# A change to a kernel

A Trainium2 kernel in raw Bass. Each change is traced through the code before it is run; then its result is given, and at the end why.

## The inputs

From the reference program:

~~~python
D_MODEL = 1024
BATCH = 1
SEQ = 512
DEPTH = 1
MIX_WIDTH = D_MODEL
N_BRANCH = 3
CONV_A_K = 3
CONF_K = 31
CHUNK = 128
SGU_HEADS = 8
SGU_HEAD_DIM = MIX_WIDTH // SGU_HEADS
D_FF = 4 * D_MODEL
EPS = 1e-6
IN_COLS = 3 * MIX_WIDTH + 2 * MIX_WIDTH + 2 * MIX_WIDTH + N_BRANCH * D_MODEL
SPLITS = tuple(int(s) for s in np.cumsum([MIX_WIDTH] * 7 + [D_MODEL] * 2))
kernel_name = "hybrid_conv_sgu_gated_block"
_drawn_inputs = setup_inputs
def setup_inputs(seed: int = 0) -> dict:
    key = jax.random.key(seed)
    ks = jax.random.split(key, 24)
    n = jax.random.normal
    f32 = jnp.float32
    def gain(k, shape):
        return 1.0 + 0.05 * n(k, shape, f32)
    return {
        "x": n(ks[0], (BATCH, SEQ, D_MODEL), f32),
        "norm_mix_pre": gain(ks[1], (DEPTH, D_MODEL)),
        "norm_mix_post": gain(ks[2], (DEPTH, D_MODEL)),
        "norm_ffn_pre": gain(ks[3], (DEPTH, D_MODEL)),
        "norm_ffn_post": gain(ks[4], (DEPTH, D_MODEL)),
        "w_in": n(ks[5], (DEPTH, D_MODEL, IN_COLS), f32) * D_MODEL ** -0.5,
        "conv_a_w": n(ks[6], (DEPTH, CONV_A_K, MIX_WIDTH), f32) * CONV_A_K ** -0.5,
        "conf_dw_w": n(ks[7], (DEPTH, CONF_K, MIX_WIDTH), f32) * CONF_K ** -0.5,
        "conf_dw_b": 0.02 * n(ks[8], (DEPTH, MIX_WIDTH), f32),
        "conf_ln_g": gain(ks[9], (DEPTH, MIX_WIDTH)),
        "conf_ln_b": 0.02 * n(ks[10], (DEPTH, MIX_WIDTH), f32),
        "sgu_ln_g": gain(ks[11], (DEPTH, MIX_WIDTH)),
        "sgu_ln_b": 0.02 * n(ks[12], (DEPTH, MIX_WIDTH), f32),
        "sgu_ws": n(ks[13], (DEPTH, SGU_HEADS, CHUNK, CHUNK), f32) * CHUNK ** -0.5,
        "sgu_b": 1.0 + 0.1 * n(ks[14], (DEPTH, SGU_HEADS, CHUNK), f32),
        "w_branch": n(ks[15], (DEPTH, N_BRANCH, MIX_WIDTH, D_MODEL), f32) * MIX_WIDTH ** -0.5,
        "w_out": n(ks[16], (DEPTH, D_MODEL, D_MODEL), f32) * D_MODEL ** -0.5,
        "w_ff1": n(ks[17], (DEPTH, D_MODEL, D_FF), f32) * D_MODEL ** -0.5,
        "w_ff2": n(ks[18], (DEPTH, D_FF, D_MODEL), f32) * D_FF ** -0.5,
    }
def setup_inputs(seed=0):
    import zlib
    import numpy as np
    out = dict(_drawn_inputs(seed))
    spreads = {}
    factors = {'conf_dw_b': 4.471,
     'conf_ln_g': 2.931,
     'conf_ln_b': 8.0,
     'sgu_ln_g': 4.687,
     'sgu_ln_b': 8.0}
    for name, (base, spread) in spreads.items():
        noise = np.random.default_rng([zlib.crc32(name.encode()), seed]).standard_normal(out[name].shape)
        drawn = base * np.exp(spread * noise) if base else spread * noise
        out[name] = __import__('jax').numpy.asarray(drawn.astype(out[name].dtype))
    for name, factor in factors.items():
        out[name] = (out[name] * factor).astype(out[name].dtype)
    return out
~~~

## The kernel

This version passes the check below. Parts that the changes do not touch are left out, as marked.

~~~python
from contextlib import ExitStack
import concourse.bass as bass
from concourse import mybir
F32 = mybir.dt.float32
F32R = mybir.dt.float32r
ALU = mybir.AluOpType
ACT = mybir.ActivationFunctionType
P = 128
D = 1024
SEQ = 512
KT = D // P
CH = SEQ // P
# ... lines 13 to 16 left out
QUARTERS = 4
# ... lines 18 to 20 left out
RING = 4
RAW = 2
WARM = 9
FIRST = 1 + 2 * P
X_LOADS = ((0,), (1,), (2, 3), (4, 5), (6, 7))
SUMSQ_BEFORE = {0: (0, 1), 1: (2, 3)}
NORMED_BEHIND = {3: (0, 1, 2, 3), 4: (4, 5, 6, 7)}
COL_A = 0
COL_CONF = COL_A + CONV_A
COL_CONF_B = COL_CONF + CONF_K
COL_LN_G = COL_CONF_B + 1
# ... lines 32 to 34 left out
COLS = COL_SGU_B + 1
ROW_MIX_POST, ROW_FFN_PRE, ROW_FFN_POST = range(3)
U_V = 0
# ... lines 38 to 48 stand in the diff
BLOCK_UNITS = KT
SET_OF = {1: "11", 2: "12", 4: "22", 5: "22-21", 3: "21+12-11-22", 6: "21-22-11", 7: "11-21"}
X_DONE = {"11": 4, "12": 4, "22": 7, "22-21": 8, "21+12-11-22": 9, "21-22-11": 10, "11-21": 11}
H_ORDER = ("22", "22-21", "11", "12", "21+12-11-22", "21-22-11", "11-21")
H_SLOT = {"22": 4, "22-21": 0, "11-21": 0, "11": 1, "21-22-11": 1, "12": 2, "21+12-11-22": 3}
PLAIN = {1: (0, 0), 2: (1, 0), 3: (1, 1)}
ADDED = {6: (1, 1), 4: (1, 0)}
MADE = (5, 7)
MADE_OF = {5: ((0, 0), (0, 1)), 7: ((1, 1), (0, 1))}
MADE_UNITS = 2 * len(MADE)
SUM_BYTES = 8192
MATRICES = 2 * QUARTERS
# ... lines 61 to 74 left out
    _, f, product, h = piece_of(u)
# ... lines 76 to 78 left out
def ff_loads(u):
    many = sum(is_loaded(v) for v in earlier_in_slot(u)) + 1
    return 16 * (U_FF // RAW + many if ff_slot(u) < RAW else many)
def sums_in_slot(u):
    return 16 * (sum(by_dma(v) for v in earlier_in_slot(u)) + 1)
def block_at(f, block):
    k_half, n_half = block
# ... lines 86 to 92 stand in the diff
    return 6 if product == 2 else up_bank(q, product)
ON_TOP_OF = {6: 1, 7: 6, 4: 7, 3: 5}
ADDS = {1: (1, 0, 1), 2: (1, 0, 1), 5: (0, 1, -1), 3: (1, 1, -1), 6: (1, 1, -1), 7: (0, 1, -1), 4: (0, 0, 1)}
# ... lines 96 to 117 left out
class Count:
    def __init__(self, first, i=None, per=0):
        self.first, self.i, self.per = first, i, per
    def plus(self, n):
        return Count(self.first + n, self.i, self.per)
    def times(self, n, more=0):
        here = n * self.first + more
        return here if self.i is None else self.i * (n * self.per) + here
    @property
    def ring(self):
        return self.first % RING
    @property
    def raw(self):
        return self.first % RAW
    def loads(self):
        here = 16 * (self.first // RAW + 1)
# ... lines 134 to 140 stand in the diff
        def sb(name, shape, dt=F32):
            place[name] = -(-nc.sbuf_base // 32) * 32
            return ctx.enter_context(nc.sbuf_tensor(name, shape, dt))
        def over(name, shape, first, skip=0, dt=F32):
            return nc.alloc_sbuf_tensor_at(name, shape, dt, offset=place[first] + 4 * skip)
        def sem(name):
            return ctx.enter_context(nc.semaphore(name))
        raw = sb("raw", [P, RAW, D])
        w_hi = sb("w_hi", [P, RING, D], F32R)
        w_lo = sb("w_lo", [P, RING, D], F32R)
        b_hi = sb("b_hi", [P, KT, SEQ], F32R)
        b_lo = sb("b_lo", [P, KT, SEQ], F32R)
        a_hi = sb("a_hi", [P, KT, SEQ], F32R)
        a_lo = sb("a_lo", [P, KT, SEQ], F32R)
        c_hi = sb("c_hi", [P, KT, SEQ], F32R)
        c_lo = sb("c_lo", [P, KT, SEQ], F32R)
        wide = sb("wide", [P, CH * D])
        by_token = wide[:, :].rearrange("p (c n) -> p c n", c=CH)
        merged = wide[:, :].rearrange("p (k t) -> p k t", k=KT)
        glu = sb("glu", [P, KT, PAD + SEQ])
        glu_flat = glu[:, :, :].rearrange("p k t -> p (k t)")
        row = [glu_flat[:, n * D:(n + 1) * D] for n in range(3)]
        weighted = glu_flat[:, 3 * D:4 * D]
        nrm = glu_flat[:, 0:KT * SEQ].rearrange("p (k t) -> p k t", k=KT)
        xt_all = glu_flat[:, 0:KT * (SEQ + 1)].rearrange("p (k t) -> p k t", k=KT)
        xt = xt_all[:, :, 1:]
        conf_flat = sb("conf", [P, KT * SEQ])
        conf = conf_flat[:, :].rearrange("p (k t) -> p k t", k=KT)
# ... lines 169 to 176 left out
        y_a = sb("y_a", [P, SEQ])
# ... lines 178 to 193 left out
        ps = ctx.enter_context(nc.psum_tensor("ps", [P, 8, 512], F32))
# ... lines 195 to 202 left out
        def set_over(name, first, skip=0, many=4):
            return over(name, [P, many, CH, HALF_T], first, skip * D, dt=F32R)
# ... lines 205 to 209 left out
        for n, name in enumerate(("11", "12", "22", "11-21")):
            xs_hi[name], xs_lo[name] = x_plain_hi[:, n], x_plain_lo[:, n]
        for n, name in enumerate(("22-21", "21-22-11", "21+12-11-22")):
            xs_hi[name], xs_lo[name] = x_diff_hi[:, n], x_diff_lo[:, n]
        hs_hi, hs_lo = {}, {}
        for name, n in H_SLOT.items():
# ... lines 216 to 221 stand in the diff
        h_of = {"22": plain("h22", "duo"), "21": plain("h21", "y_a"), "11": plain("h11", "conf", 0),
                "12": plain("h12", "conf", 1)}
        back = over("back", [P, CH, D], "b_hi")
        end = over("end", [P, 4, D], "b_lo")
        end_row = end[:, 0, :]
# ... lines 227 to 232 stand in the diff
        x_again = sem("x_again")
        table_ready = sem("table_ready")
        first_loaded = sem("first_loaded")
# ... lines 236 to 245 left out
        rows_again = sem("rows_again")
# ... lines 247 to 249 left out
        w_lo_ready = sem("w_lo_ready")
        unit_done = sem("unit_done")
# ... lines 252 to 289 left out
        gated = sem("gated")
        merged_ready = sem("merged_ready")
        merged_hi = sem("merged_hi")
        merged_lo = sem("merged_lo")
# ... lines 294 to 307 left out
        y_c_lo = sem("y_c_lo")
# ... lines 309 to 336 left out
        block = ctx.enter_context(nc.Block())
        @block.sync
        def _(sp):
            def load(unit, slot):
                sp.dma_start(raw[:, slot, :], units_d[unit]).then_inc(raw_loaded[slot], 16)
            def x_load(c):
                sp.dma_start(resid[:, c, :], x_d[c * P:(c + 1) * P, :]).then_inc(x_loaded[c], 16)
            def xt_load(n):
                ks = X_LOADS[n]
# ... lines 346 to 352 left out
            for u in range(RAW, 3 * RAW):
                sp.wait_ge(w_lo_ready, u - RAW + 1)
                load(u, u % RAW)
                if u == RAW:
                    xt_load(4)
                elif u < 2 * RAW + 1:
                    for c in range(CH // 2):
                        x_load(CH // 2 * (u - RAW - 1) + c)
# ... lines 361 to 370 stand in the diff
                    slot = ff_slot(u)
                    if earlier_in_slot(u):
                        sp.wait_ge(w_lo_ready, earlier_in_slot(u)[-1] + 1)
                    elif slot < 2:
                        sp.wait_ge(w_lo_ready, u - RAW + 1)
                    elif slot < 4:
                        sp.wait_ge(spatial_done, KT)
                        sp.wait_ge(a_step, 3 * KT)
# ... lines 379 to 385 stand in the diff
                        sp.wait_ge(mixed_kept[CH - 2 + h], 16)
                        sp.wait_ge(sumsq_ready, 4 * CH)
                    if product in MADE:
                        src = made_d[(2 * q + f) * MADE_UNITS + 2 * MADE.index(product) + h]
                    else:
                        src = units_d[block_of(u, PLAIN[product])]
                    sp.dma_start(slots[slot], src).then_inc(raw_loaded[slot], 16)
            ff_load(0, UP, 1)
            ff_load(0, UP, 2)
            for product in MADE:
                sp.wait_ge(made[product], 16 * MATRICES)
# ... lines 397 to 436 left out
        def _(pool):
# ... lines 438 to 446 left out
            def inverse_rms(n, column, second=None):
                nonlocal steps
                pool.wait_ge(sumsq_ready, max(column, second or 0) + 1)
                other = 0.0 if second is None else sumsq[:, second:second + 1]
# ... lines 451 to 458 left out
            def load_spatial(j, slot):
                pool.dma_start(ws_raw[:, slot, :], ws_d[j]).then_inc(spatial_loaded[slot], 16)
                pool.dma_start(bs_row[:, slot, :],
                               bs_d[j:j + 1, :].to_broadcast([P, P])).then_inc(spatial_loaded[slot], 16)
            def load_sums(j, slot):
                pool.dma_start(sum_row[:, slot, :],
                               col_sums_d[j:j + 1, :].to_broadcast([P, P])).then_inc(spatial_loaded[slot], 16)
            def second_block(m, product):
# ... lines 467 to 476 stand in the diff
                                        compare_op=ALU.is_ge, fill=0.0, base=0, pattern=[[1, P]],
                                        channel_multiplier=-1).then_inc(ws_masked, 1)
# ... lines 479 to 487 left out
            nc.gpsimd.tensor_scalar(v_rstd[:, 0, :], mv[:, :, 1], 1.0, EPS, ALU.mult,
                                    ALU.add).then_inc(v_rstd_ready, 1)
# ... lines 490 to 492 left out
            for j in range(KT):
                if j >= 2:
                    pool.wait_ge(s_step, 3 * (j - 1))
                    load_spatial(j, j % 2)
                    load_sums(j, j % 2)
# ... lines 498 to 507 stand in the diff
                    nc.gpsimd.tensor_copy(u_act[:, :], conf[:, j, :]).then_inc(chan_sum, 1)
                else:
                    pool.wait_ge(chan_sum, j)
                    nc.gpsimd.tensor_tensor(u_act[:, :], u_act[:, :], conf[:, j, :],
                                            ALU.add).then_inc(chan_sum, 1)
            for j in range(1, KT):
# ... lines 514 to 516 left out
                nc.gpsimd.tensor_tensor(nrm[:, 0, :], nrm[:, 0, :], nrm[:, j, :],
                                        ALU.add).then_inc(sq_sum, 1)
# ... lines 519 to 521 left out
            def add_block(q, f, product, halves=(0, 1)):
                for h in halves:
                    u = ff_unit(q, f, product, h)
                    slot = ff_slot(u)
# ... lines 526 to 542 left out
        def _(act):
            def copy_hi(dst, src, scale=1.0):
                return nc.scalar.activation(dst, src, ACT.Copy, scale=scale)
            def split_hi(u, into=None, free=True):
                act.wait_ge(raw_loaded[u.raw], u.loads())
                if free and u.first >= RING:
                    act.wait_ge(unit_done, u.times(1, 1 - RING))
                copy_hi(w_hi[:, u.ring, :] if into is None else into,
                        raw[:, u.raw, :]).then_inc(w_hi_ready, 1)
# ... lines 552 to 561 left out
            def after(u):
                act.wait_ge(unit_done, u.times(1, 1))
# ... lines 564 to 571 left out
            def gain_hi(n):
                act.wait_ge(xt_loaded[n], 16)
                for k in X_LOADS[n]:
                    nc.scalar.activation(c_hi[:, k, :], xt[:, k, :], ACT.Copy,
                                         scale=xt_all[:, k, 0:1]).then_inc(gained_hi, 1)
            act.wait_ge(first_loaded, 16)
            nc.scalar.activation(c_hi[:, 0, 0:2 * P], xt[:, 0, 0:2 * P], ACT.Copy,
                                 scale=xt_all[:, 0, 0:1]).then_inc(first_hi, 1)
            act.wait_ge(xt_loaded[0], 16)
            nc.scalar.activation(c_hi[:, 0, 2 * P:], xt[:, 0, 2 * P:], ACT.Copy,
                                 scale=xt_all[:, 0, 0:1]).then_inc(gained_hi, 1)
            act.wait_ge(raw_loaded[0], 16)
            copy_hi(w_hi[:, 0, HALF:], raw[:, 0, HALF:]).then_inc(w_hi_ready, 1)
            gain_hi(1)
            for n in range(1, CH):
                gain_hi(n + 1)
                split_hi(Count(n))
            def xn_hi(ks):
# ... lines 590 to 595 stand in the diff
                for c in SUMSQ_BEFORE.get(n, ()):
                    act.wait_ge(x_loaded[c], 16)
                    if c == 0:
# ... lines 599 to 603 left out
                if n == CH - 2:
                    act.wait_ge(rstd_spread, 1)
                    nc.scalar.activation(row_rstd[:, :], ps[:, 2 * CH - 1, :], ACT.Copy).then_inc(row_rstd_ready, 1)
                split_hi(u.plus(RING))
                if n == 2 * CH - 2:
                    act.wait_ge(ws_turned, 1)
                    nc.scalar.activation(sum_by_head, ps[0:KT, CH - 1, 0:P], ACT.Copy).then_inc(sums_copied, 1)
# ... lines 611 to 613 left out
                if n % CH == CH - 1:
                    half = n // CH
                    for c in range(CH):
                        act.wait_ge(rstd_ready, c + 1)
                        nc.scalar.activation(by_token[:, c, half * HALF:(half + 1) * HALF],
# ... lines 619 to 625 stand in the diff
                              ).then_inc(first_copied[f], 16)
            def mix_tile(u, j, b):
                tile = j.times(1)
# ... lines 629 to 631 left out
                after(u)
                if j.first:
                    act.wait_ge(glu_ready, j.times(1))
                nc.scalar.activation(th, ps[:, 0, :], ACT.Tanh, scale=0.5).then_inc(th_ready, 1)
# ... lines 636 to 640 left out
                nc.scalar.activation(conf[:, tile, :], glu[:, tile, 0:SEQ], ACT.Identity,
                                     bias=cols[:, tile, COL_CONF_B:COL_CONF_B + 1],
                                     scale=cols[:, tile, COL_CONF:COL_CONF + 1]
# ... lines 644 to 680 left out
            def gate(u, n, b):
                after(u)
                if n.first >= 2:
                    act.wait_ge(gated, n.times(1, -1))
                nc.scalar.activation(duo[:, b, :], ps[:, 2 * b, :], ACT.Tanh,
                                     scale=0.5).then_inc(gate_ready, 1)
                split_hi(u.plus(RING))
            def behind_branch(u):
                after(u.plus(1))
                split_hi(u.plus(1 + RING))
            for b in range(2):
                gate(Count(U_GATE + 2 * b), Count(b), b)
                behind_branch(Count(U_GATE + 2 * b))
            with act.Fori(0, KT // 2 - 1) as i:
                for b in range(2):
# ... lines 696 to 701 stand in the diff
                if j in (2, 3):
                    for t in range(4 * (j - 2), 4 * (j - 1)):
                        act.wait_ge(centred, t + 1)
                        nc.scalar.activation(nrm[:, t, :], conf[:, t, :], ACT.Square).then_inc(squared, 1)
# ... lines 706 to 708 left out
                if j == 4:
                    act.wait_ge(sq_sum, KT - 1)
                    act.wait_ge(stat_done, 1)
                    copy_hi(stat_hi[:, :], nrm[:, 0, :]).then_inc(stat_hi_ready, 1)
                behind_branch(u)
                if j == 0:
                    act.wait_ge(chan_sum, KT)
                    copy_hi(stat_hi[:, :], u_act[:, :]).then_inc(stat_hi_ready, 1)
                for t in SILU_TILES.get(j, ()):
                    act.wait_ge(scaled, t + 1)
                    nc.scalar.activation(nrm[:, t, :], conf[:, t, :], ACT.Identity,
                                         bias=cols[:, t, COL_LN_B:COL_LN_B + 1],
                                         scale=cols[:, t, COL_LN_G:COL_LN_G + 1]).then_inc(affine, 1)
                    act.wait_ge(affine, t + 1)
                    nc.scalar.activation(conf[:, t, :], nrm[:, t, :], ACT.Tanh,
                                         scale=0.5).then_inc(silu_th, 1)
# ... lines 725 to 743 stand in the diff
                for n in units:
                    act.wait_ge(unit_done, U_OUT + n + 1)
                    ff_hi(U_FF + n, free=False)
            def part(c):
                return slice(c % 2 * P, (c % 2 + 1) * P)
            def x_turned(c):
                for g in range(2):
                    act.wait_ge(turned, 2 * c + g + 1)
                    src = ps[:, 2 * c + g, :].rearrange("p (k t) -> p k t", k=CH)
                    if c < 2:
                        name = ("11", "12")[g]
                        dst = x_of[name][:, :, part(c)]
# ... lines 756 to 903 left out
        def _(dve):
            def lo(dst, src, hi, scale=None):
                if scale is None:
                    return nc.vector.tensor_tensor(dst, src, hi, ALU.subtract)
                return nc.vector.scalar_tensor_tensor(out=dst, in0=src, scalar=scale, in1=hi,
                                                      op0=ALU.mult, op1=ALU.subtract)
            def split_lo(u, into=None, hi=None):
                dve.wait_ge(w_hi_ready, u.times(1, 1))
                lo(w_lo[:, u.ring, :] if into is None else into, raw[:, u.raw, :],
                   w_hi[:, u.ring, :] if hi is None else hi).then_inc(w_lo_ready, 1)
# ... lines 914 to 917 left out
            def after(u):
                dve.wait_ge(unit_done, u.times(1, 1))
# ... lines 920 to 941 left out
            for n in range(2 * CH):
# ... lines 943 to 955 left out
                for k in ks:
                    dve.wait_ge(act_hi_ready, k + 1)
                    lo(a_lo[:, k, :], xt[:, k, :], a_hi[:, k, :]).then_inc(act_lo_ready, 1)
# ... lines 959 to 962 left out
            nc.vector.tensor_scalar(taps, taps, 0.5, None, ALU.mult).then_inc(cols_scaled, 1)
            statistics(1)
            dve.wait_ge(bn_ready, 2 * CH)
            for c in range(CH):
                nc.vector.bn_aggr(mv[:, c, :], bn[:, c, :, :]).then_inc(bn_ready, 1)
            dve.wait_ge(v_rstd_ready, 2)
# ... lines 969 to 974 stand in the diff
            def conf_taps(tile, first, many, before):
                for n in range(many):
# ... lines 977 to 979 left out
                    nc.vector.scalar_tensor_tensor(
                        out=conf[:, tile, :], in0=glu[:, tile, k:k + SEQ],
                        scalar=cols[:, tile, COL_CONF + k:COL_CONF + k + 1], in1=conf[:, tile, :],
                        op0=ALU.mult, op1=ALU.add).then_inc(conf_tap, 1)
# ... lines 984 to 1064 left out
            def add_branch(u, n, j, b, first=False):
                after(u.plus(1))
                dve.wait_ge(gate_ready, n.times(1, 1))
                into = merged[:, j.times(1), :] if first else y_a[:, :]
                if not first and n.first > KT:
                    dve.wait_ge(merged_ready, n.times(1, -KT))
                nc.vector.scalar_tensor_tensor(out=into, in0=duo[:, b, :], scalar=1.0,
                                               in1=ps[:, 2 * b + 1, :], op0=ALU.add,
                                               op1=ALU.mult).then_inc(gated, 1)
                if not first:
                    dve.wait_ge(gated, n.times(1, 1))
                    nc.vector.tensor_tensor(merged[:, j.times(1), :], merged[:, j.times(1), :],
                                            y_a[:, :], ALU.add).then_inc(merged_ready, 1)
# ... lines 1078 to 1091 left out
            for j in range(KT):
# ... lines 1093 to 1114 left out
                if j == 0:
                    dve.wait_ge(stat_hi_ready, 1)
                    lo(stat_lo[:, :], u_act[:, :], stat_hi[:, :]).then_inc(stat_lo_ready, 1)
                for t in SILU_TILES.get(j, ()):
                    dve.wait_ge(silu_th, t + 1)
                    nc.vector.scalar_tensor_tensor(out=nrm[:, t, :], in0=conf[:, t, :], scalar=1.0,
                                                   in1=nrm[:, t, :], op0=ALU.add,
                                                   op1=ALU.mult).then_inc(silu, 1)
# ... lines 1123 to 1139 stand in the diff
                return slice(c % 2 * P, (c % 2 + 1) * P)
            def x_lo(name, done, at=slice(0, HALF_T)):
                dve.wait_ge(x_hi_ready, done)
                lo(xs_lo[name][:, :, at], x_of[name][:, :, at], xs_hi[name][:, :, at]).then_inc(x_lo_ready, 1)
            def x_turned(c):
# ... lines 1145 to 1148 left out
                src = ps[:, 2 * c + 1, :].rearrange("p (k t) -> p k t", k=CH)
# ... lines 1150 to 1369 left out
        def _(pe):
# ... lines 1371 to 1377 left out
            def ready(u):
                pe.wait_ge(w_lo_ready, u.times(1, 1))
            def channel_unit(u, hi, low, bank, before_tile=None):
                ready(u)
                for k in range(KT):
                    if before_tile:
                        before_tile(k)
                    w = slice(k * P, (k + 1) * P)
                    mm = products(bank, w_hi[:, u.ring, w], w_lo[:, u.ring, w], hi[:, k, :], low[:, k, :],
                                  k == 0, k == KT - 1)
                mm.then_inc(unit_done, 1)
# ... lines 1389 to 1491 left out
            def pair(u, hi, low, b, whole=None):
                channel_unit(u, a_hi, a_lo, 2 * b)
                if whole is not None:
                    pe.wait_ge(whole, KT)
                channel_unit(u.plus(1), hi, low, 2 * b + 1)
# ... lines 1497 to 1504 left out
            for j in range(KT):
                u = Count(U_GATE + 2 * KT + 2 * j)
                channel_unit(u, a_hi, a_lo, 2 * (j % 2))
                if j == 2:
                    statistic(0)
                pe.wait_ge(y_s_lo, KT)
# ... lines 1511 to 1523 stand in the diff
                        turn(c, c, 2 * c)
            resident_products(U_OUT, c_hi, c_lo, a_hi, a_lo,
                              lambda piece: pe.wait_ge(merged_lo, 2 * piece + 2), turn_between)
            def on(product):
                return product in ON_TOP_OF
            def up_unit(q, product, h, between=None):
# ... lines 1530 to 1532 left out
                for e in range(2):
                    out = ps[:, up_bank(q, product) + h, e * HALF_T:(e + 1) * HALF_T]
                    free = on(product) or e == 1
                    for k in range(CH):
# ... lines 1537 to 1539 left out
                        nc.tensor.matmul(out, w_hi[:, u % RING, w], low[:, k, :], start=False, stop=False,
                                         skip_group_check=free)
# ... lines 1542 to 1594 left out
def kernel(x, norm_mix_pre, norm_mix_post, norm_ffn_pre, norm_ffn_post, w_in, conv_a_w, conf_dw_w,
# ... lines 1596 to 1600 left out
    def channel_units(w):
        return w.reshape(KT, P, -1, P).transpose(2, 1, 0, 3).reshape(-1, P, D)
    def token_units(w):
        return w.reshape(CH, 2, P, 2, HALF).transpose(3, 0, 2, 1, 4).reshape(-1, P, D)
# ... lines 1605 to 1617 stand in the diff
        "x_in": np.asarray(x)[0],
        "xt_in": np.concatenate([np.asarray(norm_mix_pre)[0][:, None], np.asarray(x)[0].T],
                                axis=1).reshape(KT, P, SEQ + 1),
        "units_in": np.concatenate(units),
        "cols_in": by_channel.reshape(COLS, KT, P).transpose(2, 1, 0),
# ... lines 1623 to 1635 left out
~~~

## The check

Each version is built for the chip and then run in the instruction-level simulator with its race detector on. The run must end, and the outputs must be finite and agree with the reference within bounds. A version can fail by a data race, a semaphore race, a deadlock, NaN or inf, wrong values, a read of memory that it has not written, or a refusal by the build. The simulator fills memory that was never written with NaN and refuses most reads of bytes that still belong to an earlier tile.

## Change 1, to the kernel above

~~~diff
--- before.py
+++ after.py
@@ -38,11 +38,18 @@
 U_MIX = U_V + 2 * CH
 PER_TILE = 6
 U_GATE = U_MIX + PER_TILE * KT
-U_OUT = U_GATE + 3 * 2 * KT
+U_G = U_GATE + 4 * KT
+G_UNITS = 14
+U_B = U_G + G_UNITS
+U_OUT = U_B + KT
 U_FF = U_OUT + KT
 HALF_T = SEQ // 2
 UP, DOWN = 0, 1
 ORDER = ((1, 2, 5, 3, 6, 7, 4), (5, 1, 2, 3, 6, 7, 4))
+assert G_UNITS == 2 * len(ORDER[UP])
+D_G = U_G
+D_B = D_G + KT
+D_FF = D_B + 2 * KT
 PER_BLOCK = 2 * len(ORDER[UP])
 PER_QUARTER = 2 * PER_BLOCK
 UNITS = U_FF + QUARTERS * PER_QUARTER
@@ -86,7 +93,19 @@
     return 2 * (2 * k_half + n_half) if f == UP else CH * n_half + 2 * (1 - k_half)
 def block_of(u, block):
     q, f, _, h = piece_of(u)
-    return U_FF + (2 * q + f) * BLOCK_UNITS + block_at(f, block) + h
+    return D_FF + (2 * q + f) * BLOCK_UNITS + block_at(f, block) + h
+G_MADE = (5, 7, 6, 4)
+G_SUMS = MATRICES * MADE_UNITS
+G_FIRST = {5: (0, 0), 7: (1, 1), 6: (1, 1), 4: (1, 0)}
+G_SECOND = {5: (0, 1), 7: (0, 1)}
+G_SOURCE = {6: 5, 4: 6}
+G_SETS = {"22-21": 0, "11-21": 1, "21-22-11": 2, "21+12-11-22": 3}
+def g_unit(product, h):
+    return U_G + 2 * ORDER[UP].index(product) + h
+def g_made(product):
+    return G_SUMS + 2 * G_MADE.index(product)
+def g_block(block):
+    return D_G + block_at(UP, block)
 def up_bank(q, product):
     return 4 if product == 2 else 2 * (q % 2) if product in (1, 6, 7, 4) else 2 - 2 * (q % 2)
 def down_bank(q, product):
@@ -134,7 +153,8 @@
         return here if self.i is None else self.i * (16 * self.per // RAW) + here
 def build(nc, x_d, xt_d, units_d, cols_d, rows_d, ws_d, bs_d, wsr_d, out_d):
     kept_d = nc.dram_tensor("mixed_kept", (SEQ, D), F32, kind="Internal").ap()
-    made_d = nc.dram_tensor("weight_sums", (MATRICES * MADE_UNITS, P, D), F32, kind="Internal").ap()
+    made_d = nc.dram_tensor("weight_sums", (G_SUMS + 2 * len(G_MADE), P, D), F32, kind="Internal").ap()
+    xn_d = nc.dram_tensor("normed_x", (2, P, KT, HALF_T), F32, kind="Internal").ap()
     col_sums_d = nc.dram_tensor("spatial_sums", (KT, P), F32, kind="Internal").ap()
     with ExitStack() as ctx:
         place = {}
@@ -216,6 +236,18 @@
             hs_hi[name], hs_lo[name] = (h_hi[:, n], h_lo[:, n]) if n < 4 else (h22_hi[:, 0], h22_lo[:, 0])
         def plain(name, first, skip=0):
             return over(name, [P, CH, HALF_T], first, skip * D)
+        g_home = nrm
+        g_of = {name: g_home[:, CH * n:CH * (n + 1), HALF_T * t:HALF_T * (t + 1)]
+                for name, (t, n) in {"22": (0, 0), "21": (0, 1), "11": (1, 1), "12": (1, 0)}.items()}
+        xn_raw = {name: plain(f"xn_{name}", "conf", n) for n, name in enumerate(("21", "22", "11", "12"))}
+        xn_diff = {"22-21": xn_raw["22"], "11-21": xn_raw["21"], "21-22-11": xn_raw["11"],
+                   "21+12-11-22": xn_raw["12"]}
+        g_hi, g_lo = set_over("g_hi", "c_hi"), set_over("g_lo", "c_lo")
+        gs_hi = {name: g_hi[:, n] for name, n in G_SETS.items()}
+        gs_lo = {name: g_lo[:, n] for name, n in G_SETS.items()}
+        for name, (t, k) in {"11": (0, 0), "12": (0, 1), "22": (1, 1)}.items():
+            gs_hi[name] = a_hi[:, CH * k:CH * (k + 1), HALF_T * t:HALF_T * (t + 1)]
+            gs_lo[name] = a_lo[:, CH * k:CH * (k + 1), HALF_T * t:HALF_T * (t + 1)]
         x_of = {"11": plain("x11", "b_hi", 3), "12": plain("x12", "b_lo", 3), "21": plain("x21", "y_a"),
                 "22-21": plain("x22_21", "conf"), "21-22-11": plain("x_s2", "c_hi", 0),
                 "21+12-11-22": plain("x_s4", "c_hi", 1), "11-21": plain("x_s3", "c_hi", 2)}
@@ -227,6 +259,15 @@
         last_weighted = {2: end[:, 1, :], 3: end[:, 2, :], 0: end[:, 3, :], 1: over("end_a", [P, D], "a_hi")}
         raw_loaded = [sem(f"raw_loaded{n}") for n in range(SLOTS)]
         first_copied = [sem(f"first_copied{f}") for f in range(2)]
+        g_summed = {product: sem(f"g_summed{product}") for product in G_MADE}
+        xn_stored = sem("xn_stored")
+        xn_loaded = [sem(f"xn_loaded{n}") for n in range(2)]
+        g_diff = sem("g_diff")
+        g_hi_ready = sem("g_hi_ready")
+        g_lo_ready = sem("g_lo_ready")
+        g_kept = sem("g_kept")
+        g_joined = sem("g_joined")
+        g_tanh = sem("g_tanh")
         made = {product: sem(f"made{product}") for product in MADE}
         raw_added = [sem(f"raw_added{n}") for n in range(SLOTS)]
         x_loaded = [sem(f"x_loaded{n}") for n in range(CH)]
@@ -361,10 +402,24 @@
             sp.dma_start(cols[:, :, :], cols_d).then_inc(cols_loaded, 16)
             sp.wait_ge(sumsq_ready, 1)
             sp.dma_start(ws_all, wsr_d).then_inc(ws_all_loaded, 16)
-            with sp.Fori(3, U_FF // RAW) as i:
+            with sp.Fori(3, U_G // RAW) as i:
                 for slot in range(RAW):
                     sp.wait_ge(w_lo_ready, i * RAW + (slot - RAW + 1))
                     load(i * RAW + slot, slot)
+            for product in ORDER[UP]:
+                for h in range(2):
+                    u = g_unit(product, h)
+                    sp.wait_ge(w_lo_ready, u - RAW + 1)
+                    if product in G_MADE:
+                        sp.wait_ge(g_summed[product], 32)
+                        sp.dma_start(raw[:, u % RAW, :], made_d[g_made(product) + h]
+                                     ).then_inc(raw_loaded[u % RAW], 16)
+                    else:
+                        load(g_block(PLAIN[product]) + h, u % RAW)
+            with sp.Fori(U_B // RAW, U_FF // RAW) as i:
+                for slot in range(RAW):
+                    sp.wait_ge(w_lo_ready, i * RAW + (slot - RAW + 1))
+                    load(i * RAW + (slot + D_B - U_B), slot)
             def ff_load(q, f, product, halves=(0, 1)):
                 for h in halves:
                     u = ff_unit(q, f, product, h)
@@ -379,7 +434,7 @@
                         sp.wait_ge(s_step, 3 * KT)
                         sp.wait_ge(stat_done, 2)
                     elif slot < 6:
-                        sp.wait_ge(y_c_lo, KT)
+                        sp.wait_ge(merged_ready, 2 * KT)
                     elif slot < 8:
                         sp.wait_ge(mixed_in, 4 * CH)
                     else:
@@ -467,10 +522,27 @@
                 q, f = divmod(m, 2)
                 pool.wait_ge(first_copied[f], 16 * len(MADE) * (q + 1 if product == 5 else QUARTERS))
                 at = m * MADE_UNITS + 2 * MADE.index(product)
-                source = U_FF + m * BLOCK_UNITS + block_at(f, MADE_OF[product][1])
+                source = D_FF + m * BLOCK_UNITS + block_at(f, MADE_OF[product][1])
                 pool.dma_start(made_d[at:at + 2].rearrange("h p n -> (h p) n"),
                                units_d[source:source + 2].rearrange("h p n -> (h p) n"),
                                accum_op=ALU.add, max_dma_last_dim=SUM_BYTES).then_inc(made[product], 16)
+            def g_sum(product, step):
+                into = made_d[g_made(product):g_made(product) + 2].rearrange("h p n -> (h p) n")
+                if step == 0:
+                    at = g_block(G_FIRST[product])
+                    pool.dma_start(into, units_d[at:at + 2].rearrange("h p n -> (h p) n")
+                                   ).then_inc(g_summed[product], 16)
+                    return
+                pool.wait_ge(g_summed[product], 16)
+                if product in G_SOURCE:
+                    pool.wait_ge(g_summed[G_SOURCE[product]], 32)
+                    at = g_made(G_SOURCE[product])
+                    other = made_d[at:at + 2]
+                else:
+                    at = g_block(G_SECOND[product])
+                    other = units_d[at:at + 2]
+                pool.dma_start(into, other.rearrange("h p n -> (h p) n"), accum_op=ALU.add,
+                               max_dma_last_dim=SUM_BYTES).then_inc(g_summed[product], 16)
             def mask_spatial(slot, loads):
                 pool.wait_ge(spatial_loaded[slot], loads)
                 nc.gpsimd.affine_select(out=ws_raw[:, slot, :], in_=ws_raw[:, slot, :],
@@ -498,10 +570,13 @@
                 mask_spatial(j % 2, 48 * (j // 2 + 1))
                 if j:
                     second_block(j - 1, 5)
+                    g_sum(G_MADE[(j - 1) // 2], (j - 1) % 2)
             second_block(MATRICES - 1, 5)
             for j in range(KT):
                 if j % 2 == 0:
                     second_block(j // 2, 7)
+                elif j == 1:
+                    g_sum(G_MADE[3], 1)
                 pool.wait_ge(conf_tap, KT * (N_OWN + N_NEXT) + N_LATE * (j + 1))
                 if j == 0:
                     pool.wait_ge(s_step, 3 * KT)
@@ -590,6 +665,9 @@
                 for k in ks:
                     act.wait_ge(xn_ready, k + 1)
                     copy_hi(a_hi[:, k, :], xt[:, k, :]).then_inc(act_hi_ready, 1)
+                if ks and ks[-1] == KT - 1:
+                    for t in range(2):
+                        act.dma_start(xn_d[t], xt[:, :, HALF_T * t:HALF_T * (t + 1)]).then_inc(xn_stored, 16)
             for n in range(2 * CH):
                 u = Count(U_V + n)
                 after(u)
@@ -619,7 +697,7 @@
                                              ps[:, half * CH + c, :], ACT.Gelu_apprx_tanh,
                                              scale=rstd[:, c:c + 1]).then_inc(v_ready, 1)
             def copy_first(j, f, product):
-                source = j.times(BLOCK_UNITS, U_FF + block_at(f, MADE_OF[product][0]))
+                source = j.times(BLOCK_UNITS, D_FF + block_at(f, MADE_OF[product][0]))
                 into = j.times(MADE_UNITS, 2 * MADE.index(product))
                 act.dma_start(made_d[bass.ds(into, 2)].rearrange("h p n -> (h p) n"),
                               units_d[bass.ds(source, 2)].rearrange("h p n -> (h p) n")
@@ -696,6 +774,10 @@
                     u = Count(U_GATE + 4 + 2 * b, i, 4)
                     gate(u, Count(2 + b, i, 2), b)
                     behind_branch(u)
+            def load_xn(n):
+                t = 1 - n
+                act.dma_start(conf_flat[:, 2 * D * n:2 * D * (n + 1)], xn_d[t].rearrange("p k t -> p (k t)")
+                              ).then_inc(xn_loaded[n], 16)
             for j in range(KT):
                 u = Count(U_GATE + 2 * KT + 2 * j)
                 gate(u, Count(KT + j), j % 2)
@@ -725,19 +807,78 @@
                 for t in SILU_TILES.get(j, ()):
                     act.wait_ge(silu, t + 1)
                     copy_hi(b_hi[:, t, :], nrm[:, t, :], 0.5).then_inc(y_c_hi, 1)
+                if j == KT - 2:
+                    load_xn(0)
+            load_xn(1)
+            def g_done(product, h):
+                act.wait_ge(unit_done, g_unit(product, h) + 1)
+            def g_behind(product, h):
+                split_hi(Count(g_unit(product, h) + RING))
+            def g_set_hi(name, done):
+                act.wait_ge(g_diff, done)
+                copy_hi(gs_hi[name], xn_diff[name][:, :, :]).then_inc(g_hi_ready, 1)
+            def g_keep(product, name, h=None):
+                bank = up_bank(0, product)
+                if h is None:
+                    dst, src = g_of[name], ps[:, bank:bank + 2, :].rearrange("p b (e t) -> p (b e) t", e=2)
+                else:
+                    dst = g_of[name][:, 2 * h:2 * h + 2, :]
+                    src = ps[:, bank + h, :].rearrange("p (e t) -> p e t", e=2)
+                nc.scalar.activation(dst, src, ACT.Copy).then_inc(g_kept, 1)
+            def g_gate(name, sign):
+                nc.scalar.activation(g_of[name], g_of[name], ACT.Tanh, scale=0.5 * sign).then_inc(g_tanh, 1)
+            g_set_hi("22-21", 1)
+            g_done(1, 0)
+            g_behind(1, 0)
+            g_done(1, 1)
+            g_behind(1, 1)
             act.wait_ge(y_c_lo, KT)
+            g_keep(1, "22")
+            g_done(2, 0)
+            g_behind(2, 0)
+            g_set_hi("21+12-11-22", 4)
+            g_set_hi("21-22-11", 3)
+            g_done(2, 1)
+            g_behind(2, 1)
+            g_set_hi("11-21", 2)
+            for h in range(2):
+                g_done(5, h)
+                g_keep(5, "11", h)
+                g_behind(5, h)
+            g_done(3, 0)
+            g_behind(3, 0)
+            act.wait_ge(g_joined, 1)
+            g_gate("22", 1.0)
+            g_done(3, 1)
+            g_keep(3, "21")
+            g_behind(3, 1)
+            for h in range(2):
+                g_done(6, h)
+                g_behind(6, h)
+            act.wait_ge(g_lo_ready, len(G_SETS))
             act.dma_start(resid[:, :, :], x_d.rearrange("(c p) n -> p c n", p=P)).then_inc(x_again, 16)
-            for n, r in enumerate((ROW_MIX_POST, ROW_FFN_PRE)):
-                act.dma_start(row[n], rows_d[r:r + 1, :].to_broadcast([P, D])).then_inc(rows_again, 16)
-            with act.Fori(0, KT // 2) as i:
-                for b in range(2):
-                    u = Count(U_GATE + 4 * KT + 2 * b, i, 4)
-                    j = Count(b, i, 2)
-                    gate(u, Count(2 * KT + b, i, 2), b)
-                    after(u.plus(1))
-                    act.wait_ge(merged_ready, j.times(1, KT + 1))
-                    copy_hi(c_hi[:, j.times(1), :], merged[:, j.times(1), :], 0.5).then_inc(merged_hi, 1)
-                    split_hi(u.plus(1 + RING))
+            act.wait_ge(g_joined, 3)
+            g_gate("21", -1.0)
+            for h in range(2):
+                g_done(7, h)
+                g_behind(7, h)
+            act.wait_ge(g_joined, 5)
+            g_gate("11", -1.0)
+            for h in range(2):
+                g_done(4, h)
+                g_behind(4, h)
+            bank = up_bank(0, 4)
+            nc.scalar.activation(g_of["12"], ps[:, bank:bank + 2, :].rearrange("p b (e t) -> p (b e) t", e=2),
+                                 ACT.Tanh, scale=0.5).then_inc(g_tanh, 1)
+            for j in range(KT):
+                u = Count(U_B + j)
+                after(u)
+                split_hi(u.plus(RING))
+                act.wait_ge(merged_ready, KT + j + 1)
+                copy_hi(c_hi[:, j, :], merged[:, j, :], 0.5).then_inc(merged_hi, 1)
+                if j == CH - 1:
+                    for n, r in enumerate((ROW_MIX_POST, ROW_FFN_PRE)):
+                        act.dma_start(row[n], rows_d[r:r + 1, :].to_broadcast([P, D])).then_inc(rows_again, 16)
             for n in range(CH):
                 split_hi(Count(U_OUT + CH + n), resident(a_hi, n), free=False)
             def first_ff(units):
@@ -969,6 +1110,7 @@
             for c in range(CH):
                 nc.vector.tensor_scalar(by_token[:, c, :], by_token[:, c, :], mv[:, c, 0:1],
                                         v_rstd[:, 1, c:c + 1], ALU.subtract, ALU.mult).then_inc(v_normed, 1)
+            dve.wait_ge(xn_stored, 32)
             nc.vector.memset(glu[:, :, 0:PAD], 0.0).then_inc(pads_ready, 1)
             nc.vector.memset(prod[:, 0:CONV_A - 1], 0.0).then_inc(pads_ready, 1)
             dve.wait_ge(pads_ready, 2)
@@ -1123,17 +1265,84 @@
                 for t in SILU_TILES.get(j, ()):
                     dve.wait_ge(y_c_hi, t + 1)
                     lo(b_lo[:, t, :], nrm[:, t, :], b_hi[:, t, :], 0.5).then_inc(y_c_lo, 1)
-            with dve.Fori(0, KT // 2) as i:
-                for b in range(2):
-                    u = Count(U_GATE + 4 * KT + 2 * b, i, 4)
-                    j = Count(b, i, 2)
-                    after(u)
-                    split_lo(u.plus(RING))
-                    add_branch(u, Count(2 * KT + b, i, 2), j, b)
-                    split_lo(u.plus(1 + RING))
-                    dve.wait_ge(merged_hi, j.times(1, 1))
-                    lo(c_lo[:, j.times(1), :], merged[:, j.times(1), :], c_hi[:, j.times(1), :],
-                       0.5).then_inc(merged_lo, 1)
+            def g_done(product, h):
+                dve.wait_ge(unit_done, g_unit(product, h) + 1)
+            def g_behind(product, h):
+                split_lo(Count(g_unit(product, h) + RING))
+            def g_minus(name, first, second):
+                nc.vector.scalar_tensor_tensor(out=xn_diff[name][:, :, :], in0=xn_diff[first][:, :, :], scalar=-1.0,
+                                               in1=xn_raw[second][:, :, :], op0=ALU.mult,
+                                               op1=ALU.subtract).then_inc(g_diff, 1)
+            def g_less(name, first, second):
+                nc.vector.tensor_tensor(xn_diff[name][:, :, :], xn_raw[first][:, :, :], xn_raw[second][:, :, :],
+                                        ALU.subtract).then_inc(g_diff, 1)
+            def g_set_lo(name, done):
+                dve.wait_ge(g_hi_ready, done)
+                lo(gs_lo[name], xn_diff[name][:, :, :], gs_hi[name]).then_inc(g_lo_ready, 1)
+            def g_join(product, name, h=None):
+                bank = up_bank(0, product)
+                if h is None:
+                    at, src = g_of[name], ps[:, bank:bank + 2, :].rearrange("p b (e t) -> p (b e) t", e=2)
+                else:
+                    at = g_of[name][:, 2 * h:2 * h + 2, :]
+                    src = ps[:, bank + h, :].rearrange("p (e t) -> p e t", e=2)
+                nc.vector.tensor_tensor(at, src, at, ALU.add).then_inc(g_joined, 1)
+            dve.wait_ge(xn_loaded[0], 16)
+            g_less("22-21", "22", "21")
+            g_done(1, 0)
+            g_behind(1, 0)
+            g_set_lo("22-21", 1)
+            g_done(1, 1)
+            g_behind(1, 1)
+            dve.wait_ge(xn_loaded[1], 16)
+            g_less("11-21", "11", "21")
+            dve.wait_ge(g_diff, 2)
+            g_minus("21-22-11", "22-21", "11")
+            dve.wait_ge(g_diff, 3)
+            g_minus("21+12-11-22", "21-22-11", "12")
+            g_done(2, 0)
+            g_behind(2, 0)
+            g_set_lo("21+12-11-22", 2)
+            g_done(2, 1)
+            g_behind(2, 1)
+            dve.wait_ge(g_kept, 1)
+            g_join(2, "22")
+            g_set_lo("21-22-11", 3)
+            g_done(5, 0)
+            g_behind(5, 0)
+            g_set_lo("11-21", 4)
+            g_done(5, 1)
+            g_behind(5, 1)
+            for h in range(2):
+                g_done(3, h)
+                g_behind(3, h)
+            dve.wait_ge(g_kept, 4)
+            for h in range(2):
+                g_done(6, h)
+                g_join(6, "21", h)
+                g_behind(6, h)
+            for h in range(2):
+                g_done(7, h)
+                g_join(7, "11", h)
+                g_behind(7, h)
+            for h in range(2):
+                g_done(4, h)
+                g_behind(4, h)
+            for j in range(KT):
+                u = Count(U_B + j)
+                after(u)
+                if j == 0:
+                    dve.wait_ge(g_tanh, 4)
+                dve.wait_ge(merged_ready, KT + j)
+                nc.vector.scalar_tensor_tensor(out=y_a[:, :], in0=g_home[:, j, :], scalar=1.0,
+                                               in1=ps[:, 4 + j % 4, :], op0=ALU.add,
+                                               op1=ALU.mult).then_inc(gated, 1)
+                dve.wait_ge(gated, 2 * KT + j + 1)
+                nc.vector.tensor_tensor(merged[:, j, :], merged[:, j, :], y_a[:, :],
+                                        ALU.add).then_inc(merged_ready, 1)
+                split_lo(u.plus(RING))
+                dve.wait_ge(merged_hi, j + 1)
+                lo(c_lo[:, j, :], merged[:, j, :], c_hi[:, j, :], 0.5).then_inc(merged_lo, 1)
             for n in range(CH):
                 split_lo(Count(U_OUT + CH + n), resident(a_lo, n), resident(a_hi, n))
             def part(c):
@@ -1511,13 +1720,37 @@
                 channel_unit(u.plus(1), c_hi, c_lo, 2 * (j % 2) + 1)
                 if j == 4:
                     statistic(1)
-            first_gate = Count(U_GATE + 4 * KT)
-            channel_unit(first_gate, a_hi, a_lo, 0)
-            channel_unit(first_gate.plus(1), b_hi, b_lo, 1, lambda k: pe.wait_ge(y_c_lo, k + 1))
-            pair(first_gate.plus(2), b_hi, b_lo, 1)
-            with pe.Fori(0, KT // 2 - 1) as i:
-                for b in range(2):
-                    pair(Count(U_GATE + 4 * KT + 4 + 2 * b, i, 4), b_hi, b_lo, b)
+            def g_bank_free(product, h):
+                if product == 3:
+                    pe.wait_ge(g_kept, 2 + h)
+                elif product == 6:
+                    pe.wait_ge(g_kept, 1)
+                elif product in (7, 4):
+                    pe.wait_ge(g_joined, {7: 2, 4: 4}[product] + h)
+            for product in ORDER[UP]:
+                name = SET_OF[product]
+                again = product in ON_TOP_OF
+                if name in G_SETS:
+                    pe.wait_ge(g_lo_ready, 1 + ("22-21", "21+12-11-22", "21-22-11", "11-21").index(name))
+                for h in range(2):
+                    u = g_unit(product, h)
+                    ready(Count(u))
+                    g_bank_free(product, h)
+                    for e in range(2):
+                        out = ps[:, up_bank(0, product) + h, e * HALF_T:(e + 1) * HALF_T]
+                        free = again or e == 1
+                        for k in range(CH):
+                            w = slice((CH * e + k) * P, (CH * e + k + 1) * P)
+                            nc.tensor.matmul(out, w_hi[:, u % RING, w], gs_hi[name][:, k, :],
+                                             start=not free and k == 0, stop=False, skip_group_check=free)
+                            nc.tensor.matmul(out, w_hi[:, u % RING, w], gs_lo[name][:, k, :], start=False, stop=False,
+                                             skip_group_check=free)
+                            mm = nc.tensor.matmul(out, w_lo[:, u % RING, w], gs_hi[name][:, k, :], start=False,
+                                                  stop=k == CH - 1, skip_group_check=free)
+                    mm.then_inc(unit_done, 1)
+            pe.wait_ge(y_c_lo, KT)
+            for j in range(KT):
+                channel_unit(Count(U_B + j), b_hi, b_lo, 4 + j % 4)
             def turn_between(n, piece):
                 for c in range(CH - 1):
                     if (n, piece) == (BLOCKS.index((c, 1)) + 2, 1):
@@ -1605,13 +1838,14 @@
     a_h, a_b, a_c, c_a, c_g, s_u, s_v, g_a, g_c, g_s = np.split(np.asarray(w_in)[0], 10, axis=1)
     w_branch, w_out = np.asarray(w_branch)[0], np.asarray(w_out)[0]
     w_ff1, w_ff2 = np.asarray(w_ff1)[0], np.asarray(w_ff2)[0]
+    def block_units(w):
+        return w.reshape(2, CH, P, 2, 2, 2, P).transpose(0, 3, 4, 2, 5, 1, 6).reshape(-1, P, D)
     def interleave(*parts):
         return np.stack([channel_units(p) for p in parts], axis=1).reshape(-1, P, D)
     units = [token_units(s_v), interleave(c_g, c_a, a_h, a_c, a_b, s_u), interleave(g_a, w_branch[0]),
-             interleave(g_s, w_branch[2]), interleave(g_c, w_branch[1]), token_units(w_out)]
+             interleave(g_s, w_branch[2]), block_units(g_c), channel_units(w_branch[1]), token_units(w_out)]
     for q in range(QUARTERS):
-        up = w_ff1[:, q * D:(q + 1) * D].reshape(2, CH, P, 2, 2, 2, P)
-        units += [up.transpose(0, 3, 4, 2, 5, 1, 6).reshape(-1, P, D), token_units(w_ff2[q * D:(q + 1) * D])]
+        units += [block_units(w_ff1[:, q * D:(q + 1) * D]), token_units(w_ff2[q * D:(q + 1) * D])]
     by_channel = np.concatenate([np.asarray(a)[0].reshape(-1, D) for a in
                                  (conv_a_w, conf_dw_w, conf_dw_b, conf_ln_g, conf_ln_b, sgu_ln_g, sgu_ln_b)])
     arrays = {
~~~

### Trace

1. Hunks in order.
- Constants: `U_G`, `G_UNITS = 14`, `U_B`, `U_OUT` move; `D_G`, `D_B`, `D_FF` index `units_d`.
- `block_of` uses `D_FF`; helpers `g_unit`, `g_made`, `g_block`.
- DRAM: `made_d` grows by 8 units; new `xn_d` (2, P, 8, 256).
- Views: `g_of` on `nrm`, `xn_raw` over `conf`, `g_hi`/`g_lo` over `c_hi`/`c_lo`, plain sets on `a_hi`/`a_lo`.
- New semaphores: `g_summed`, `xn_stored`, `xn_loaded`, `g_diff`, `g_hi_ready`, `g_lo_ready`, `g_kept`, `g_joined`, `g_tanh`.
- SP: three load phases; slots 4 and 5 wait `merged_ready` 16.
- Pool: `g_sum` copies and accumulating DMAs.
- ACT: stores `xt` to `xn_d`, `load_xn`, the g sequence, the branch loop, moved `resid` and `row` loads.
- DVE: `xn_stored` wait before the memset, differences, joins, branch loop.
- PE: 14 g units on banks 0–5, 8 branch units on banks 4–7.
- Host: `block_units(g_c)`, `channel_units(w_branch[1])`.

2. Indices. `U_MIX` = 8, `U_GATE` = 56, `U_G` = 88, `U_B` = 102, `U_OUT` = 110, `U_FF` = 118 (was 112). `D_G` = 88, `D_B` = 96, `D_FF` = 112. Host list: g_c 88–95, w_branch[1] 96–103, w_out 104–111, FF from 112. SP's last loop loads u − 6: 102→96, 110→104, 117→111. The units agree. `raw_loaded` gets one load per unit, so `16 * (first // RAW + 1)` holds.

3. `g_sum` calls. j = 1..7 give (5,0), (5,1), (7,0), (7,1), (6,0), (6,1), (4,0); the second loop gives (4,1). Each accumulate waits `g_summed` 16 and, for the products in `G_SOURCE`, its source's 32; SP waits 32. Only one DMA is in flight per semaphore. Weights: W5 = (0,0)+(0,1), W6 = (1,1)+W5, W4 = (1,0)+W6, W7 = (1,1)+(0,1).

4. Algebra, with a=(0,0), b=(0,1), c=(1,0), d=(1,1) and x the xn blocks.
- P1 = x11·a, P2 = x12·c, "22" = P1+P2, the block (t0, n0), correct.
- P5 = (x22−x21)(a+b), kept as "11". P3 on top gives "21" = P5 + (x21+x12−x11−x22)·d only if the sign holds.
- `g_minus`: −(x22−x21) − x11 = x21−x22−x11; then −(that) − x12 = x22+x11−x21−x12, the negative of the name.
- With S = x21−x22−x11: bank after P6 = x11a + S(d+a+b) = (x21−x22)(a+b+d) − x11(b+d). "21" = (x22−x21)(a+b) + (x22+x11−x21−x12)d + that = −x12d − x11b. Sign −1 gives (t0, n1), correct.
- P7 = (x11−x21)(b+d): bank = (x21−x22)(a+b+d) − x21(b+d). "11" = that + P5 = −x22d − x21b; sign −1 gives (t1, n1).
- P4 = x22(a+b+c+d): bank = x21a + x22c, the block (t1, n0) = "12". All four gates come out right.

5. `xn_raw` contents. `load_xn(0)` puts t=1 at conf 0..2047: k0–3 is "21", k4–7 is "22". `load_xn(1)` puts t=0 at 2048..4095: "11", "12". In-place order: "22"←22−21, "21"←11−21, "11"←S from raw 11 (waits `g_diff` 2), "12" (waits 3). `g_less("11-21")` overwrites "21", which the first `g_less` read; `g_set_lo("22-21", 1)` between them waits `g_hi_ready` 1, which follows ACT's `g_diff` 1. Ordered.

6. `load_xn` overwrites `conf`: are its last users finished? DVE reads `conf[t]` in the `silu` instruction, and ACT waits `silu` t+1 before the issue. `load_xn(0)` at j = 6 covers tiles 0–3; `SILU_TILES` is left out, so whether those tiles are done by then is not shown. `load_xn(1)` follows the last `silu` wait. The DMA writes under `conf_flat` and DVE reads under `xn_*` after `xn_loaded`; the bytes are written before the read.

7. `xn_d` store. It is issued after ACT waited `xn_ready` 8, so `xt` is final. Later writers of `glu`: the memset waits `xn_stored` 32. Some earlier uses of `glu` in that phase are left out.

8. `g_hi` over `c_hi`. `g_set_hi("22-21")` writes c_hi tiles 0–1. PE last read `c_hi` in unit 87; ACT's `behind_branch` at j = 7 does `after(u.plus(1))`, `unit_done` 88. DVE's `g_set_lo` waits `g_hi_ready`, which carries that order to `c_lo`. Later `copy_hi(c_hi[:, j])` follows `after(U_B + j)`, past every g unit.

9. PSUM entry. Unit 88 writes bank 0 (last used by gate unit 84, j = 6), unit 89 bank 1 (branch unit 85). `ready(88)` needs the split behind unit 84, which ACT issues after its Tanh read of bank 0, the same shape as the old loop. `ready(89)` needs DVE's split behind 85; the old removed block put `add_branch` before that split, and the j-loop lines are left out. Product 5 (banks 2, 3) waits `g_lo_ready` 1 and later splits, far behind j = 7.

10. Bank reads against accumulation. Product 1 banks 0–1: `g_keep(1)`, product 6 waits `g_kept` 1. Product 5: `g_kept` 2, 3; product 3 h waits 2+h. `g_joined`: 22→1, 21→2, 3, 11→4, 5; product 7 waits 2+h, product 4 waits 4+h. Gates wait 1, 3, 5. Join 7 reads "11", kept earlier under DVE's `g_kept` 4. ACT `g_keep(5, h=0)` reads bank 2 while PE writes bank 3: different banks. Unit 102 writes bank 4 after `ready(102)`, a DVE split issued after DVE's later waits behind `g_join(2)`; PE also waited `g_joined` 5. Closed.

11. Written bits. e = 1 has `start=False` after e = 0's start cleared the bank; the Trainium skill, PSUM — Partial Sum Buffer, states such a matmul overwrites where the bit is clear. On-top products find both halves set and add.

12. Branch loop banks. Unit 106 reuses bank 4, read by DVE at j = 0. `ready(106)` needs `split_lo` issued after `dve.wait_ge(gated, 17)`. `y_a` reuse waits `merged_ready` KT+j. `g_of` writes to `nrm` follow `y_c_lo` KT.

13. `row[0..1]` lie on `nrm` tiles 0–3. The DMA is issued at j = 3 after `merged_ready` 12, which follows DVE's reads of `g_home[:, 0..3]`. `resid` placement is left out; its load now waits `g_lo_ready` 4, the last read of the `conf` area. Slots 4–5 now wait `merged_ready` 16, past every `g_home` read.

14. Deadlock? ACT `g_set_hi("21+12-11-22", 4)` needs `g_diff` 4; DVE reaches it after splits 92 and 93, which ACT issues earlier. PE's product 5 needs `g_lo_ready` 1 and split 92; product 3 needs split 94 and `g_lo_ready` 2, both produced after unit 90. DVE `g_kept` 4 follows ACT's `g_done(3, 1)`. No cycle appears. The `w_out` units' first use of banks 0–1 follows `merged_lo`, which follows `g_tanh` 4.

15. Weighing. Indices, algebra, counts and bank hand-overs close on the printed lines. The riskiest new access is the `load_xn(0)` DMA over `conf`, closed by `act.wait_ge(silu, t + 1)` for tiles finished by j = 6; a data race there or on a left-out alias is the possible fault, none is certain. The forecast is a pass.

Verdict before the run: it passes the check (chance of passing: 66 in 100).

### Result

The version read memory that it had not written, or went out of bounds.

~~~text
RuntimeError: Attempt to read data for sbuf tensor xn_22_63 (id: 54) accessed memory that's potentially conflicting with
  - conf (line 163, 
~~~

## Trying a fix

The message, cut after "line 163,", refuses a read of `xn_22_63` because its bytes still belong to `conf`. `load_xn(0)` writes `xn_d[1]` into `conf_flat[:, 0:2048]`, so that data lands under the name `conf`. After `xn_loaded[0]` reaches 16, `g_less("22-21", "22", "21")` reads floats 1024 to 2047 through `xn_raw["22"]`, a separate tensor placed over `conf` that nothing has written. The order is right, the owner is wrong; the change's `conf_flat` destination in `load_xn` sets it off. Step 6 took the order for enough. The load must write through the tensor that is read. One tensor per half keeps one DMA and a count of 16 each, and leaves the upper half to `conf` meanwhile. The printed `g_of`, `g_hi`, `g_lo` and `a_hi` sets are read under the names that write them.

~~~diff
--- before.py
+++ after.py
@@ -240,5 +240,7 @@
         g_of = {name: g_home[:, CH * n:CH * (n + 1), HALF_T * t:HALF_T * (t + 1)]
                 for name, (t, n) in {"22": (0, 0), "21": (0, 1), "11": (1, 1), "12": (1, 0)}.items()}
-        xn_raw = {name: plain(f"xn_{name}", "conf", n) for n, name in enumerate(("21", "22", "11", "12"))}
+        xn_home = [over(f"xn_home{n}", [P, KT, HALF_T], "conf", 2 * D * n) for n in range(2)]
+        xn_raw = {name: xn_home[n][:, CH * k:CH * (k + 1), :]
+                  for name, (n, k) in {"21": (0, 0), "22": (0, 1), "11": (1, 0), "12": (1, 1)}.items()}
         xn_diff = {"22-21": xn_raw["22"], "11-21": xn_raw["21"], "21-22-11": xn_raw["11"],
                    "21+12-11-22": xn_raw["12"]}
@@ -777,5 +779,5 @@
             def load_xn(n):
                 t = 1 - n
-                act.dma_start(conf_flat[:, 2 * D * n:2 * D * (n + 1)], xn_d[t].rearrange("p k t -> p (k t)")
+                act.dma_start(xn_home[n][:, :, :].rearrange("p k t -> p (k t)"), xn_d[t].rearrange("p k t -> p (k t)")
                               ).then_inc(xn_loaded[n], 16)
             for j in range(KT):
~~~

Each half is now written and read through one tensor: 8 x 256 floats from offset 0 or 2048 of `conf`, the same bytes as before, with both counts still 16. The in-place differences stay inside these tensors. No space is added. The risk is what the refusal hid: a read of `conf` tiles 0 to 3 after `load_xn(0)`, which rests on the unprinted `SILU_TILES`, or a left-out alias or race in the later branch steps. A pass is more likely than not. Chance of passing: 73 in 100.

The patched version passed the check.

The run confirms that a load written through `xn_home`, the tensor that is read, satisfies the ownership check. Both DMAs move the same bytes to the same places under the same waits, so the patch quiets the check while the program does the same as before, and the patched version was not run on a chip. It gives up no overlap and no part of the change. The printed lines show no other place to mend.

## Why change 1 failed

The rule comes from the simulator and the check's text: for most reads, bytes must be written under the tensor that reads them, and a semaphore does not transfer them. Before the change, the printed uses of `conf` in this phase wrote and read it under its own name.

On a chip the address arithmetic gives the same bytes, and the Trainium skill, DMA: Bandwidth & Descriptors, states that data has landed once the full 16 arrives. Only the checker objects.

The trace in hindsight. Step 6 reached the place and closed it wrongly: "the bytes are written before the read." It checked order and address, and assumed that a write under one name serves a read under another. By contrast `g_hi` and `g_lo` are written under their own names, by `g_set_hi` and `g_set_lo`, before they are read. Step 15 inherited the error and called no fault certain; this one occurs on every schedule.

Step 4 stands: `SET_OF[4]` is "22" and W4 = a+b+c+d, as written there. The possible race of `load_xn(0)` over `conf`, which steps 6 and 15 raised, keeps the same waits in the patched version and was not reported.

To carry over. When a change lays a new tensor over an existing buffer with `over` or `alloc_sbuf_tensor_at`, find the instruction whose destination is that new tensor before its first read. If the load went in under the underlying buffer's name, the simulator refuses most such reads, however well ordered they are.
